# A change to a kernel

A Trainium2 kernel in raw Bass. Each change is traced through the code before it is run; then its result is given, and at the end why.

## The inputs

From the reference program:

~~~python
D_MODEL = 1024
BATCH = 1
SEQ = 1024
DEPTH = 1
ROPE_THETA = 500000.0
NORM_EPS = 1e-6
NEG_INF = -1e30
BLK = 128
A_HEADS = 8
HEAD_DIM = 64
A_ROT_DIM = HEAD_DIM // 4
DIL_PATTERNS = ((128, 1), (512, 4), (2048, 16))
A_WIDTH = A_HEADS * HEAD_DIM
B_HEADS = 8
MLA_Q_RANK = 256
MLA_KV_RANK = 128
MLA_NOPE = 64
MLA_ROPE = 32
MLA_V = 64
B_WIDTH = B_HEADS * MLA_V
MIX_WIDTH = A_WIDTH + B_WIDTH
IN_SPLITS = (A_WIDTH, A_WIDTH, A_WIDTH, MLA_Q_RANK, MLA_KV_RANK, MLA_ROPE)
IN_WIDTH = sum(IN_SPLITS)
PEER_HEADS = 8
PEER_NKEYS = 128
PEER_EXPERTS = PEER_NKEYS * PEER_NKEYS
PEER_QDIM = 256
PEER_TOPK = 16
PEER_CHUNK = 128
kernel_name = "hybrid_dilated_mla_peer_layer"
_drawn_inputs = setup_inputs
def setup_inputs(seed: int = 0) -> dict:
    key = jax.random.key(seed)
    ks = jax.random.split(key, 17)
    nrm = lambda k, shape, scale: jax.random.normal(k, shape, jnp.float32) * scale
    gain = lambda k, shape: 1.0 + 0.02 * jax.random.normal(k, shape, jnp.float32)
    x = jax.random.normal(ks[0], (BATCH, SEQ, D_MODEL), jnp.float32)
    offset = jax.random.randint(ks[1], (BATCH, 1), 0, 1024, dtype=jnp.int32)
    positions = (jnp.arange(SEQ, dtype=jnp.int32)[None, :] + offset).astype(jnp.int32)
    return {
        "x": x,
        "positions": positions,
        "g_mix": gain(ks[2], (DEPTH, D_MODEL)),
        "w_in": nrm(ks[3], (DEPTH, D_MODEL, IN_WIDTH), D_MODEL ** -0.5),
        "g_cq": gain(ks[4], (DEPTH, MLA_Q_RANK)),
        "w_uq": nrm(ks[5], (DEPTH, MLA_Q_RANK, B_HEADS * (MLA_NOPE + MLA_ROPE)), MLA_Q_RANK ** -0.5),
        "g_ckv": gain(ks[6], (DEPTH, MLA_KV_RANK)),
        "w_ukv": nrm(ks[7], (DEPTH, MLA_KV_RANK, B_HEADS * (MLA_NOPE + MLA_V)), MLA_KV_RANK ** -0.5),
        "w_out": nrm(ks[8], (DEPTH, MIX_WIDTH, D_MODEL), MIX_WIDTH ** -0.5),
        "g_ffn": gain(ks[9], (DEPTH, D_MODEL)),
        "w_pq": nrm(ks[10], (DEPTH, D_MODEL, PEER_HEADS * PEER_QDIM), D_MODEL ** -0.5),
        "sub_keys": nrm(ks[11], (DEPTH, PEER_HEADS, 2, PEER_NKEYS, PEER_QDIM // 2), (PEER_QDIM // 2) ** -0.5),
        "u_emb": nrm(ks[12], (DEPTH, PEER_EXPERTS, D_MODEL), D_MODEL ** -0.5),
        "v_emb": nrm(ks[13], (DEPTH, PEER_EXPERTS, D_MODEL), PEER_HEADS ** -0.5),
        "g_final": gain(ks[14], (D_MODEL,)),
    }
def setup_inputs(seed=0):
    import zlib
    import numpy as np
    out = dict(_drawn_inputs(seed))
    spreads = {}
    factors = {'g_mix': 4.135, 'g_cq': 7.603, 'g_ckv': 4.954, 'g_final': 8.261, 'g_ffn': 8.0}
    for name, (base, spread) in spreads.items():
        noise = np.random.default_rng([zlib.crc32(name.encode()), seed]).standard_normal(out[name].shape)
        drawn = base * np.exp(spread * noise) if base else spread * noise
        out[name] = __import__('jax').numpy.asarray(drawn.astype(out[name].dtype))
    for name, factor in factors.items():
        out[name] = (out[name] * factor).astype(out[name].dtype)
    return out
~~~

## The kernel

This version passes the check below. Parts that the changes do not touch are left out, as marked.

~~~python
from contextlib import ExitStack
import concourse.bass as bass
from concourse import mybir
P = 128
SEQ = 1024
D = 1024
NT = SEQ // P
KD = D // P
BANK = 512
HA, EA, ROT_A = 8, 64, 16
HM, NOPE, ROPE, VM = 8, 64, 32, 64
EM = NOPE + ROPE
# ... lines 13 to 24 left out
PH, NKEY, PQ, TOPK = 8, 128, 256, 16
HALFQ = PQ // 2
RUN = [TOPK // (a + 1) for a in range(TOPK)]
RUN_AT = [sum(RUN[:a]) for a in range(TOPK)]
NC_ = sum(RUN)
NEXP = NKEY * NKEY
SPT = 3
# ... lines 32 to 37 stand in the diff
BIG = 1e30
ONE = 1
LOWEST = -3.0e38
# ... lines 41 to 50 left out
        self.eng, self.sem, self.n = eng, sem, 0
# ... lines 52 to 65 left out
def open_counts(nc, sems):
    with nc.Block() as block:
        @block.sync
        def _(sp):
            for s in sems:
                sp.sem_inc(s, ONE)
def clear_counts(nc, sems):
    with nc.Block() as block:
        @block.sync
        def _(sp):
            for s in sems:
                sp.sem_clear(s)
class Core:
    def __init__(self, nc, ctx, ins, out):
        self.nc, self.i, self.out = nc, ins, out
        self.sb = lambda name, shape, dt=f32, c=ctx: c.enter_context(nc.sbuf_tensor(name, shape, dt))
        self.ps = ctx.enter_context(nc.psum_tensor("psum", [P, 8, BANK], f32))
        self.res = self.sb("res", [P, NT, D])
        self.ident = self.sb("ident", [P, P])
        self.act_own, self.dve_own = (ctx.enter_context(nc.semaphore(n)) for n in ("act_own", "dve_own"))
        dram = lambda name, shape: nc.dram_tensor(name, shape, f32, kind="Internal").ap()
        self.scr_a = dram("scr_a", [SEQ, C_AT])
        self.scr_m = dram("scr_m", [SEQ, SM_W])
# ... lines 89 to 94 stand in the diff
        sb = lambda name, shape, dt=f32: ctx.enter_context(self.nc.sbuf_tensor(name, shape, dt))
        sem = lambda name: ctx.enter_context(self.nc.semaphore(name))
        return sb, sem
def column(v, n):
    return v.rearrange("(k p) -> p k", p=P)
def project_in(core):
    nc, ps, res = core.nc, core.ps, core.res
    I = core.i
    with ExitStack() as ctx:
        sb, sem = core.scope(ctx)
        w_in = sb("w_in", [P, KD, IN_W])
        w_uq = sb("w_uq", [P, 2, UQ_W])
        w_ukv = sb("w_ukv", [P, UKV_W])
        g_mix = sb("g_mix", [P, KD])
# ... lines 109 to 151 left out
        def _(sp):
            def load_x(n):
                sp.dma_start(res[:, 2 * n:2 * n + 2, :], x_v[:, 2 * n:2 * n + 2, :]).then_inc(x_in[n], 16)
            sp.dma_start(core.ident[:, :], I["c_ident"]).then_inc(mix_in, 16)
            load_x(0)
            for c in range(4):
                sp.dma_start(w_in[:, :, c * BANK:c * BANK + width(c)],
                             w_v[:, :, c * BANK:c * BANK + width(c)]).then_inc(w_in_in[c], 16)
# ... lines 160 to 176 left out
        def _(act):
            own = Own(act, core.act_own)
            with nc.allow_non_contiguous_dma(reason="gains and positions as columns"):
                act.dma_start(g_mix[:, :], column(I["g_mix"][0], KD)).then_inc(mix_in, 16)
# ... lines 181 to 245 left out
        def _(dve):
# ... lines 247 to 254 left out
            def normalise(n, k):
                if not isinstance(n, int):
                    dve.wait_ge(xT_done, ONE + n * 2 - 1 + k)
                nc.vector.tensor_scalar(xn[:, k, :], res[:, bass.ts(n * 2 + k, 1), :].rearrange("p o d -> p (o d)"),
                                        rstd[:, k:k + 1], None, ALU.mult).then_inc(xn_ready, 1)
            def gain(n, k):
                dve.wait_ge(xT_done, ONE + n * 2 + k + 1)
                nc.vector.tensor_tensor(
                    hT[:, k, :, :], ps[:, 0:2, :].rearrange("p b (j t) -> p (b j) t", t=P),
                    g_mix[:, :].rearrange("p (j o) -> p j o", o=1).to_broadcast([P, KD, P]),
                    ALU.mult).then_inc(hT_ready, 1)
# ... lines 266 to 320 left out
            def gain_c(n, k):
                dve.wait_ge(cnT_done, ONE + n * 2 + k + 1)
                nc.vector.tensor_tensor(
                    cT[:, k, :, :], ps[:, 6 + k, 0:3 * P].rearrange("p (j t) -> p j t", t=P),
                    g_c[:, :].rearrange("p (j o) -> p j o", o=1).to_broadcast([P, 3, P]),
                    ALU.mult).then_inc(cT_ready, 1)
# ... lines 327 to 418 left out
def attend(core, mix, mask, group, heads, dim, scr, q_at, k_at, v_at, mix_at):
    nc, ps = core.nc, core.ps
    ev = EA
    N = NT * 2
    with ExitStack() as ctx:
        sb, sem = core.scope(ctx)
# ... lines 425 to 441 left out
        scale = float(dim) ** -0.5
# ... lines 443 to 542 left out
        def copy_fill(eng, it, n):
# ... lines 544 to 546 left out
            if what == "qk":
                dst = (qT, kT)[z][:, x, c * BANK:(c + 1) * BANK]
                src = ps[0:dim, 4 + n % 2, :]
                s = -scale if z == 0 else 1.0
                if n % 2 == 0:
                    nc.scalar.activation(dst, src, ACT.Copy, scale=s).then_inc(done, 1)
                else:
                    nc.vector.tensor_scalar_mul(dst, src, s).then_inc(done, 1)
            else:
                eng.wait_ge(pv_done, ONE + (it * N + x - 1 if x else it * N))
                dst = pT[:, x % 2, z:z + c, :]
                src = ps[:, 4 + n % 2, 0:c * P].rearrange("p (j t) -> p j t", t=P)
                if n % 2 == 0:
                    nc.scalar.activation(dst, src, ACT.Copy).then_inc(done, 1)
                else:
                    nc.vector.tensor_copy(dst, src).then_inc(done, 1)
# ... lines 563 to 589 left out
        def _(dve):
            own = Own(dve, core.dve_own)
            with dve.Fori(0, heads // 2) as it:
                for kind, x in order:
# ... lines 594 to 611 left out
                    else:
# ... lines 613 to 615 left out
                        nc.vector.tensor_scalar(mix[:, i, bass.ds(it * (2 * ev) + (mix_at + k * ev), ev)],
                                                ps[:, 6 + b, 0:ev], rden[:, x:x + 1], None, ALU.mult).then_inc(o_out, 1)
                own.restart()
def project_out(core, mix, w_out, w_out_in, hn_hi, hn_lo):
    nc, ps, res = core.nc, core.ps, core.res
    with ExitStack() as ctx:
        sb, sem = core.scope(ctx)
# ... lines 623 to 653 left out
        def _(sp):
            sp.dma_start(g[:, :], core.i["g_ffn"].to_broadcast([P, D])).then_inc(g_in, 16)
# ... lines 656 to 726 left out
        def _(dve):
# ... lines 728 to 738 left out
            def normalise(n, k):
# ... lines 740 to 747 left out
                nc.vector.scalar_tensor_tensor(out=hn[:, k, :], in0=row(res, n, k), scalar=rstd[:, k:k + 1],
                                               in1=g[:, :], op0=ALU.mult, op1=ALU.mult).then_inc(hn_ready, 1)
# ... lines 750 to 780 left out
def route(core, hn_hi, hn_lo, slotT, eid, eidT, sgate):
    nc, ps = core.nc, core.ps
    NS = PH * TOPK
    QT = 4
    NQ = NT // QT
    HALF = TOPK // 2
    NEAR = [HALF // (a + 1) for a in range(HALF)]
    NEAR_AT = [sum(NEAR[:a]) for a in range(HALF)]
    NN = sum(NEAR)
    with ExitStack() as ctx:
        sb, sem = core.scope(ctx)
        w_raw = sb("w_raw", [P, KD, PQ])
        w_hi = sb("w_hi", [P, KD, PQ], f32r)
        w_lo = sb("w_lo", [P, KD, PQ], f32r)
# ... lines 795 to 802 left out
        pair = sb("pair", [P, NT, NC_])
        number = sb("number", [P, NT, NC_])
        best = sb("best", [P, NT, TOPK])
        at_u = sb("at_u", [P, NT, TOPK], u32)
# ... lines 807 to 813 stand in the diff
        expert_i = sb("expert_i", [P, NDT, TOPK], i32)
        key_i = sb("key_i", [P, 2, NDT, TOPK], i32)
        slot = sb("slot", [P, 3, NDT, NS])
# ... lines 817 to 820 left out
        iota_in, parked = sem("iota_in"), sem("parked")
        w_pq_in = sem("w_pq_in")
        keys_in = [sem(f"keys_in{b}") for b in range(2)]
        hi_made, lo_made, kT_done, kT_ready = sem("wpq_hi_made"), sem("wpq_lo_made"), sem("kT_done"), sem("kT_ready")
        q_done, q_out, sc_done, sc_out, ranked = (sem(x) for x in ("q_done", "q_out", "sc_done", "sc_out", "ranked"))
        keys_ranked, number_ready, hit_ready, found_ready, summed = (sem(x) for x in (
            "keys_ranked", "number_ready", "hit_ready", "found_ready", "summed"))
# ... lines 828 to 834 stand in the diff
        @block.sync
        def _(sp):
# ... lines 837 to 842 stand in the diff
                    sp.dma_start(w_raw[:, :, :], w_v[:, :, bass.ds(it * (2 * PQ) + b * PQ, PQ)]).then_inc(w_pq_in, 16)
# ... lines 844 to 853 stand in the diff
                    pe.wait_ge(kT_ready, ONE + it * 2 + b)
                    for z in range(2):
                        last = nc.tensor.transpose(ps[:, 2, z * NKEY:(z + 1) * NKEY], keys[:, b, z, :], core.ident[:, :])
                    last.then_inc(kT_done, 1)
                    pe.wait_ge(hi_made, ONE + it * 2 + b + 1)
                    pe.wait_ge(lo_made, ONE + it * 2 + b + 1)
                    for z in range(2):
                        cs = slice(z * HALFQ, (z + 1) * HALFQ)
                        for half in range(2):
                            pe.wait_ge(q_out, ONE + (it * 8 + b * 4 + z * 2 + half - 1 if b or z or half else it * 8))
                            ts = slice(half * BANK, (half + 1) * BANK)
                            terms = [(w, x, j) for w, x in ((w_hi, hn_hi), (w_hi, hn_lo), (w_lo, hn_hi)) for j in range(KD)]
                            for n, (w, x, j) in enumerate(terms):
# ... lines 867 to 872 stand in the diff
                        pe.wait_ge(sc_out, ONE + it * 4 + b * 2 + z)
                        for i in range(NT):
# ... lines 875 to 880 stand in the diff
            last.then_inc(eidT_done, 1)
            for i in range(NDT):
                if i >= 2:
                    pe.wait_ge(slotT_ready, i - 1)
                for z in range(3):
                    last = nc.tensor.transpose(ps[:, i % 2, z * P:(z + 1) * P], slot[:, z, i, :], core.ident[:, :])
# ... lines 887 to 893 stand in the diff
                                     ACT.Copy).then_inc(kT_ready, 1)
                for z in range(2):
                    for half in range(2):
# ... lines 897 to 902 stand in the diff
                for z in range(2):
                    act.wait_ge(sc_done, ONE + h * 2 + z + 1)
                    if not first:
# ... lines 906 to 916 stand in the diff
            act.dma_start(core.scr_lo, hn_lo[:, :, T0:].bitcast(f32)).then_inc(parked, 16)
            head(0, 0, first=True)
            with act.Fori(0, NH2 - 1) as it:
                head(it * 2 + 1, 1)
# ... lines 921 to 926 stand in the diff
            for i in range(NDT):
                act.wait_ge(slotT_done, i + 1)
                nc.scalar.activation(slotT[:, :, i, :], ps[:, i % 2, 0:3 * P].rearrange("p (z t) -> p z t", z=3),
                                     ACT.Copy).then_inc(slotT_ready, 1)
        def pair_sums(eng, own, dst, src):
            for a in range(8):
                own.mark(eng.tensor_tensor(dst[:, :, RUN_AT[a]:RUN_AT[a] + RUN[a]],
                                           src[:, 0, :, a:a + 1].to_broadcast([P, NT, RUN[a]]),
                                           src[:, 1, :, 0:RUN[a]], ALU.add))
            own.mark(eng.tensor_tensor(dst[:, :, RUN_AT[8]:], src[:, 0, :, 8:16],
                                       src[:, 1, :, 0:1].to_broadcast([P, NT, 8]), ALU.add))
            own.sync()
        def near_sums(eng, own):
            for a in range(HALF):
# ... lines 941 to 945 left out
        def _(pool):
            own = Own(pool, own_p)
            with pool.Fori(0, NH2) as it:
                for b in range(2):
                    pool.wait_ge(keys_ranked, ONE + it * 2 + b + 1)
                    pool.wait_ge(found_ready, ONE + (it * 2 + b) * NQ)
                    near_sums(nc.gpsimd, own)
                    pair_sums(nc.gpsimd, own, number, top_key)
                    pool.sem_inc(number_ready, 1)
# ... lines 955 to 964 stand in the diff
                        pool.sem_inc(found_ready, 1)
                own.restart()
        @block.vector
        def _(dve):
# ... lines 969 to 988 left out
            for a in range(HALF):
                own.mark(nc.vector.tensor_copy(
                    iotas[0][:, NEAR_AT[a]:NEAR_AT[a] + NEAR[a], :],
                    iota_f[:, RUN_AT[a]:RUN_AT[a] + NEAR[a]].rearrange("p (c o) -> p c o", o=1)
                    .to_broadcast([P, NEAR[a], HALF])))
            own.restart()
            dve.wait_ge(hi_made, ONE + 1)
            nc.vector.tensor_tensor(w_lo[:, :, :], w_raw[:, :, :], w_hi[:, :, :].bitcast(f32), ALU.subtract
                                    ).then_inc(lo_made, 1)
            def look(h, q):
                if not isinstance(h, int) or h * NQ + q >= 2:
                    dve.wait_ge(found_ready, ONE + h * NQ + q - 1)
                for z in range(2):
                    c = (NN, NC_)[z]
                    nc.vector.tensor_tensor(
                        hits[z][:, q % 2, :, :, :],
                        at[:, q * QT:(q + 1) * QT, z * HALF:(z + 1) * HALF].rearrange("p i (o k) -> p i o k", o=1)
                        .to_broadcast([P, QT, c, HALF]),
                        iotas[z][:, :, :].rearrange("p (o c) k -> p o c k", o=1).to_broadcast([P, QT, c, HALF]),
# ... lines 1008 to 1014 stand in the diff
                fold(far, NC_ // 2, NC_ // 2)
                fold(near_f, NN // 2, NN // 2)
                own.sync()
                fold(far, 12, 13)
                nc.vector.tensor_reduce(expert[:, q * QT:(q + 1) * QT, 0:HALF],
                                        near_f[:, :, 0:NN // 2, :].rearrange("p i c k -> p i k c"), AX, ALU.add
                                        ).then_inc(summed, 1)
                own.sync()
                nc.vector.tensor_reduce(expert[:, q * QT:(q + 1) * QT, HALF:],
                                        far[:, :, 0:13, :].rearrange("p i c k -> p i k c"), AX, ALU.add
                                        ).then_inc(summed, 1)
            def finish_gates(h):
# ... lines 1027 to 1029 left out
                scale = den[:, :].rearrange("p (i o) -> p i o", o=1).to_broadcast([P, NT, TOPK])
# ... lines 1031 to 1035 left out
            def finish_keys(h):
                total(h, 1)
                dve.wait_ge(summed, ONE + (h + 1) * (2 * NQ))
# ... lines 1039 to 1046 left out
            def head(h, b, first=False, split_next=True):
                for z in range(2):
                    dve.wait_ge(sc_out, ONE + h * 2 + z + 1)
                    dve.sem_inc(held, 1)
                    best16(top[:, z, :, :], top_u[:, z, :, :], sc[:, z, :, :], rest)
                    dve.sem_inc(ranked, 1)
                    if z == 0 and split_next:
                        dve.wait_ge(hi_made, ONE + h + 2)
                        nc.vector.tensor_tensor(w_lo[:, :, :], w_raw[:, :, :], w_hi[:, :, :].bitcast(f32),
                                                ALU.subtract).then_inc(lo_made, 1)
# ... lines 1057 to 1083 left out
def spread_gates(core, slotT):
    nc, ps = core.nc, core.ps
    OCT = 8
    TU = BANK // NKEY
    NB = OCT // TU
    BUFS = 2
    PS_BUFS = 4
    PER_TILE = P // OCT
# ... lines 1092 to 1098 stand in the diff
        first = sb("first", [P, BUFS, OCT, NKEY])
        second = sb("second", [P, BUFS, OCT, NKEY])
        iota_f = sb("iota_g", [P, NKEY])
        iota = sb("iota_gb", [P, NKEY, OCT], bf16)
        keysT = sb("slot_keys", [P, 2, TD], bf16)
        iota_in = sem("iota_in_g")
        iota_ready, keys_ready = sem("iota_ready_g"), sem("keys_ready_g")
        ones_ready, first_ready, second_act, second_dve = (sem(x) for x in (
# ... lines 1107 to 1112 stand in the diff
            if value > 0:
                eng.wait_ge(sem_, value)
        @block.sync
        def _(sp):
            sp.dma_start(iota_f[:, :], core.i["c_iota"]).then_inc(iota_in, 16)
            dst = core.scr_g.rearrange("j i t -> i j t")
            for tile in range(NDT):
                sp.wait_ge(gates_out, (tile + 1) * PER_TILE)
                sp.dma_start(dst[:, :, tile * P:(tile + 1) * P], gates[tile % 2][:, :, :]).then_inc(sent[tile % 2], 16)
# ... lines 1122 to 1124 left out
        def _(dve):
# ... lines 1126 to 1128 left out
            nc.vector.tensor_copy(keysT[:, :, :], flat[:, 0:2, :]).then_inc(keys_ready, 1)
            dve.wait_ge(iota_ready, 1)
            dve.wait_ge(keys_ready, 1)
            for n in range(NOCT):
# ... lines 1133 to 1143 left out
                nc.vector.tensor_tensor(
                    first[:, b, :, :].rearrange("p t i -> p i t"), one1[:, b, :, :],
                    flat[:, 2, n * OCT:(n + 1) * OCT].rearrange("p (o t) -> p o t", o=1)
                    .to_broadcast([P, NKEY, OCT]), ALU.mult).then_inc(first_ready, 1)
# ... lines 1148 to 1151 left out
        def _(pe):
            for n in range(NOCT):
                b, bank = n % BUFS, NB * (n % PS_BUFS)
# ... lines 1155 to 1163 left out
        def _(act):
            def widen(n):
# ... lines 1166 to 1168 left out
                nc.scalar.activation(second[:, b, 0:ON_ACT, :], one2[:, b, :, 0:ON_ACT].rearrange("p i t -> p t i"),
                                     ACT.Copy).then_inc(second_act, 1)
            def copy_out(n):
                tile, q, bank = n // PER_TILE, n % PER_TILE, NB * (n % PS_BUFS)
                if q == 0:
                    need(act, sent[tile % 2], 16 * (tile // 2))
                act.wait_ge(spread_done, n + 1)
                nc.scalar.activation(
                    gates[tile % 2][:, :, q * OCT:(q + 1) * OCT].rearrange("p j (u t) -> p j u t", u=NB),
                    ps[:, bank:bank + NB, :].rearrange("p u (j t) -> p j u t", t=TU), ACT.Copy).then_inc(gates_out, 1)
# ... lines 1179 to 1182 left out
                copy_out(n)
def run_experts(core, eid, eidT, sgate):
    nc, ps, res = core.nc, core.ps, core.res
# ... lines 1186 to 1193 stand in the diff
    NS = SPT * P
    QUAD = 32
    QUADS = P // QUAD
# ... lines 1197 to 1200 left out
    STEPS = (SPT + 1) * P // NG
    SPAN = P // STEPS
    assert SPAN * STEPS == P and STEPS == 2 * QUADS
    with ExitStack() as ctx:
        sb, new_sem = core.scope(ctx)
        made = []
        def sem(name):
            made.append(new_sem(name))
            return made[-1]
        hn_hi, hn_lo = sb("hn_hi_e", [P, KD, TD], f32r), sb("hn_lo_e", [P, KD, TD], f32r)
        u_raw, v_raw = sb("u_raw", [P, CH, D]), sb("v_raw", [P, CH, D])
        w = sb("w", [P, CH, TD])
        u_hi, u_lo = sb("u_hi", [P, CH, KD, P], f32r), sb("u_lo", [P, CH, KD, P], f32r)
# ... lines 1214 to 1224 stand in the diff
        u_hi_ready, u_lo_ready, act_done, gelu_ready = (sem(x) for x in (
            "u_hi_ready", "u_lo_ready", "act_done", "gelu_ready"))
        w_ready, w_hi_ready, w_lo_ready, v_hi_ready, v_lo_ready = (sem(x) for x in (
            "w_ready", "w_hi_ready", "w_lo_ready", "v_hi_ready", "v_lo_ready"))
# ... lines 1229 to 1232 left out
        clear_counts(nc, made)
        block = ctx.enter_context(nc.Block())
        v_v = core.i["v_rows"].rearrange("(i j) d -> j i d", j=NKEY)
# ... lines 1236 to 1241 stand in the diff
            return SPAN * (tile + 1) + 1
        def sum_step(m):
            return opens(m // P) * STEPS + m % P
# ... lines 1245 to 1247 left out
            return [tile for tile in range(SPT) if g == SPAN * (tile + 1)]
        def closes(g):
            return [tile for tile in range(SPT) if g == opens(tile) + SPAN]
# ... lines 1251 to 1265 stand in the diff
                    need(sp, v_lo_ready, (g - 1) * CH + c + 1)
                    sp.dma_start(v_raw[:, c, :], v_v[g * CH + c]).then_inc(v_in[c], 16)
            def load_rows(tile):
                need(sp, dot_ready, tile * P)
                sp.dma_start(rows[:, :], core.scr_rows[:, tile, :]).then_inc(rows_in, 16)
            def load_tail(tile):
                need(sp, tail_out, 16 * tile)
# ... lines 1273 to 1276 left out
            load_u(0, 0)
            load_u(0, 1)
            load_rows(0)
            sp.dma_start(hn_hi[:, :, :].bitcast(f32), core.scr_hi).then_inc(hn_in, 16)
            sp.dma_start(hn_lo[:, :, :].bitcast(f32), core.scr_lo).then_inc(hn_in, 16)
# ... lines 1282 to 1308 left out
        def _(pool):
            pool.memset(strip[:, :, :], 0.0).then_inc(strip_zero, 1)
            due = {sum_step(m): m for m in range(NS)}
            for n in range(sum_step(NS - 1) + 1):
                if n < NS:
                    need(pool, dot_ready, n - U_RING + 1)
                    pool.indirect_dma_start(u_slot(n % U_RING), None, core.i["u_rows"],
                                            bass.IndirectOffsetOnAxis(eid[:, n // P, n % P:n % P + 1], 0)
                                            ).then_inc(u_row_in[n % U_RING], 16)
                if n in due:
                    m = due[n]
                    need(pool, sums_done, (m - V_RING) // QUADS + 1)
                    t = token(m)
                    pool.indirect_dma_start(v_ring[:, m % V_RING, :], None, core.i["v_rows"],
                                            bass.IndirectOffsetOnAxis(eidT[:, m // P, t:t + 1], 0)
                                            ).then_inc(v_row_in[m % V_RING], 16)
# ... lines 1325 to 1335 stand in the diff
                    for m, (x, y, j) in enumerate(terms):
                        last = nc.tensor.matmul(ps[:, a, 0:COLS], x[:, c, j, :], y[:, j, a * COLS:(a + 1) * COLS],
                                                start=m == 0, stop=m == len(terms) - 1)
                last.then_inc(act_done, 1)
            def out(g, fills):
                b = g % 2
                pe.wait_ge(w_hi_ready, (g + 1) * CH)
                pe.wait_ge(w_lo_ready, (g + 1) * CH)
                pe.wait_ge(v_hi_ready, (g + 1) * CH)
                pe.wait_ge(v_lo_ready, (g + 1) * CH)
                for f in fills:
                    i, half = f // 2, f % 2
                    F = g * FILLS + f
                    need(pe, added, F - OUT_BANKS + 1)
                    terms = [(x, y, c) for c in range(CH) for x, y in ((w_hi, v_hi), (w_hi, v_lo), (w_lo, v_hi))]
# ... lines 1351 to 1389 left out
            for g in range(NG):
# ... lines 1391 to 1396 left out
                catch_up(g * STEPS + QUADS - 1)
                out(g, range(FILLS // 2, FILLS))
            catch_up(sum_step(NS - 1))
# ... lines 1400 to 1414 stand in the diff
                    act.wait_ge(w_ready, g * CH + c + 1)
                    need(act, out_done, (g - 1) * FILLS)
                    nc.scalar.activation(w_hi[:, g % 2, c, :], w[:, c, :], ACT.Copy).then_inc(w_hi_ready, 1)
            def copy_v(g, c):
                act.wait_ge(v_in[c], 16 * (g + 1))
                need(act, out_done, g * FILLS)
                nc.scalar.activation(v_hi[:, c, :], v_raw[:, c, :], ACT.Copy).then_inc(v_hi_ready, 1)
            def tile_gelu(tile):
                act.wait_ge(dot_ready, (tile + 1) * P)
                nc.scalar.activation(dots[:, tile % 2, :], dots[:, tile % 2, :], ACT.Gelu).then_inc(row_gelu, 1)
            def chunk(g, c):
                gelu(g, c)
                copy_u(g + 1, c)
                copy_w(g, c)
            copy_u(0, 0)
            copy_u(0, 1)
            chunk(0, 0)
            chunk(0, 1)
            for g in range(NG):
# ... lines 1434 to 1436 left out
                copy_v(g, 1)
                chunk(g + 1, 0)
                chunk(g + 1, 1)
# ... lines 1440 to 1453 stand in the diff
                if g < NG:
                    dve.wait_ge(w_hi_ready, g * CH + c + 1)
                    nc.vector.tensor_tensor(w_lo[:, g % 2, c, :], w[:, c, :], w_hi[:, g % 2, c, :].bitcast(f32),
                                            ALU.subtract).then_inc(w_lo_ready, 1)
            def split_v(g, c):
                dve.wait_ge(v_hi_ready, g * CH + c + 1)
                nc.vector.tensor_tensor(v_lo[:, c, :], v_raw[:, c, :], v_hi[:, c, :].bitcast(f32), ALU.subtract
                                        ).then_inc(v_lo_ready, 1)
            def add(g, f):
# ... lines 1463 to 1467 left out
                r = res[:, i, half * BANK:(half + 1) * BANK]
# ... lines 1469 to 1554 left out
            dve.wait_ge(added, NG * FILLS)
            dve.wait_ge(sums_added, SPT)
def finish(core):
    nc, res = core.nc, core.res
    with ExitStack() as ctx:
        sb, sem = core.scope(ctx)
# ... lines 1561 to 1568 left out
        def _(sp):
            sp.dma_start(res[:, 0:SPT, :], core.scr_h).then_inc(rows_back, 16)
            sp.dma_start(g[:, :], core.i["g_final"].rearrange("(o d) -> o d", o=1).to_broadcast([P, D])).then_inc(g_in, 16)
# ... lines 1572 to 1590 left out
        def _(dve):
# ... lines 1592 to 1598 left out
            for i in range(NT):
                nc.vector.scalar_tensor_tensor(out=res[:, i, :], in0=res[:, i, :], scalar=rstd[:, i:i + 1],
                                               in1=g[:, :], op0=ALU.mult, op1=ALU.mult).then_inc(y_ready, 1)
def layer(nc, ins, out):
    with ExitStack() as ctx, ExitStack() as outer:
        core = Core(nc, ctx, ins, out)
        project_in(core)
        with ExitStack() as mid:
            sb, sem = core.scope(mid)
# ... lines 1608 to 1622 left out
            hn_hi, hn_lo = (hidden.enter_context(nc.sbuf_tensor(n, [P, KD, SEQ], f32r, side="right"))
                            for n in ("hn_hi", "hn_lo"))
            project_out(core, mix, w_out, w_out_in, hn_hi, hn_lo)
        with ExitStack() as peer:
# ... lines 1627 to 1630 left out
            slotT = slots.enter_context(nc.sbuf_tensor("slotT", [P, 3, NDT, P], f32))
# ... lines 1632 to 1677 left out
~~~

## The check

Each version is built for the chip and then run in the instruction-level simulator with its race detector on. The run must end, and the outputs must be finite and agree with the reference within bounds. A version can fail by a data race, a semaphore race, a deadlock, NaN or inf, wrong values, a read of memory that it has not written, or a refusal by the build. The simulator fills memory that was never written with NaN and refuses most reads of bytes that still belong to an earlier tile.

## Change 1, to the kernel above

~~~diff
--- before.py
+++ after.py
@@ -32,6 +32,10 @@
 T0 = SPT * P
 TD = SEQ - T0
 NDT = NT - SPT
+PRE = 16
+PRE_STEP, PRE_AT = 8, 3
+ACT_BANKS = (TD + BANK - 1) // BANK
+ACT_COLS = TD // ACT_BANKS
 TWO_PI_HI = 6.28125
 TWO_PI_LO = 1.9353071795864769e-3
 ROUND = 12582912.0
@@ -89,6 +93,7 @@
         self.scr_hi = dram("scr_hi", [P, KD, TD])
         self.scr_lo = dram("scr_lo", [P, KD, TD])
         self.scr_rows = dram("scr_rows", [P, SPT, D])
+        self.scr_act = dram("scr_act", [PRE, P, TD])
         self.scr_h = dram("scr_h", [P, SPT, D])
         self.scr_g = dram("scr_g", [NKEY, NKEY, TD])
     def scope(self, ctx):
@@ -807,7 +812,12 @@
         at = sb("at", [P, NT, TOPK], bf16)
         near = sb("near", [P, NT, NN])
         hits = [sb(f"hit{z}", [P, 2, QT, (NN, NC_)[z], HALF], bf16) for z in range(2)]
-        founds = [sb(f"found{z}", [P, 2, QT, (NN, NC_)[z], HALF]) for z in range(2)]
+        founds = [sb(f"found{z}", [P, QT, (NN, NC_)[z], HALF]) for z in range(2)]
+        u_raw = sb("u_raw_r", [P, D])
+        u_hi, u_lo = sb("u_hi_r", [P, D], f32r), sb("u_lo_r", [P, D], f32r)
+        minus = sb("minus_ident", [P, P], f32r)
+        flat = slotT[:, :, :, :].rearrange("p z i t -> p (z i t)")
+        gelus = [flat[:, m * TD:(m + 1) * TD] for m in range(2)]
         iotas = [sb(f"iota_p{z}", [P, (NN, NC_)[z], HALF], bf16) for z in range(2)]
         iota_f = sb("iota_f", [P, NC_])
         expert = sb("expert", [P, NT, TOPK])
@@ -828,7 +838,10 @@
         centred, ex_ready, slot_ready, slotT_done, slotT_ready = (sem(x) for x in (
             "centred", "ex_ready", "slot_ready", "slotT_done", "slotT_ready"))
         held, own_p = sem("dve_held_r"), sem("pool_own_r")
-        open_counts(nc, (w_pq_in, *keys_in, hi_made, lo_made, kT_done, kT_ready, q_done, q_out, sc_done, sc_out, ranked,
+        u_in, u_hi_ready, low_done, u_lo_ready, act_done, gelu_ready, minus_ready = (sem(x + "_r") for x in (
+            "u_in", "u_hi_ready", "low_done", "u_lo_ready", "act_done", "gelu_ready", "minus_ready"))
+        gelu_sent = [sem(f"gelu_sent{m}") for m in range(2)]
+        open_counts(nc, (u_in, u_hi_ready, low_done, u_lo_ready, act_done, gelu_ready, *gelu_sent, w_pq_in, *keys_in, hi_made, lo_made, kT_done, kT_ready, q_done, q_out, sc_done, sc_out, ranked,
                          keys_ranked, number_ready, hit_ready, found_ready, summed, centred, ex_ready))
         block = ctx.enter_context(nc.Block())
         NH2 = PH // 2
@@ -837,6 +850,10 @@
             w_v = core.i["w_pq"].rearrange("l (k p) n -> p (l k) n", p=P)
             k_v = core.i["sub_keys"].rearrange("l h z n c -> n (l h) z c")
             sp.dma_start(iota_f[:, :], core.i["c_iota"][:, 0:NC_]).then_inc(iota_in, 16)
+            def load_u(it, b, m):
+                sp.wait_ge(low_done, ONE + it * 8 + b * 4 + m * 2)
+                sp.dma_start(u_raw[:, :], core.i["uT"][bass.ds(it * (4 * PRE_STEP) + (b * 2 + m) * PRE_STEP + PRE_AT, 1), :, :]
+                             .rearrange("o p d -> p (o d)")).then_inc(u_in, 16)
             with sp.Fori(0, NH2) as it:
                 for b in range(2):
                     sp.wait_ge(lo_made, ONE + it * 2 + b)
@@ -844,10 +861,37 @@
                     sp.wait_ge(kT_done, ONE + (it * 2 + b - 1 if b else it * 2))
                     sp.dma_start(keys[:, b, :, :], k_v[:, bass.ts(it * 2 + b, 1), :, :].rearrange("n o z c -> n (o z) c")
                                  ).then_inc(keys_in[b], 16)
+                    load_u(it, b, 0)
+                    load_u(it, b, 1)
             sp.wait_ge(iota_in, 16)
             sp.wait_ge(parked, 32)
+            for m in range(2):
+                sp.wait_ge(gelu_sent[m], ONE + 16 * PRE // 2)
         @block.tensor
         def _(pe):
+            def early(k):
+                pe.wait_ge(u_hi_ready, ONE + k + 1)
+                for part, bank in ((0, 3), (1, 7)):
+                    if part:
+                        pe.wait_ge(gelu_ready, ONE + k)
+                    else:
+                        pe.wait_ge(u_lo_ready, ONE + k * 2)
+                    cs = slice(part * BANK, (part + 1) * BANK)
+                    nc.tensor.matmul(ps[:, bank, :], core.ident[:, :], u_raw[:, cs], start=True, stop=False)
+                    nc.tensor.matmul(ps[:, bank, :], minus[:, :], u_hi[:, cs], start=False, stop=True
+                                     ).then_inc(low_done, 1)
+                for a in range(ACT_BANKS):
+                    ts = slice(T0 + a * ACT_COLS, T0 + (a + 1) * ACT_COLS)
+                    if a:
+                        pe.wait_ge(u_lo_ready, ONE + k * 2 + 2)
+                    terms = [(x, y, j) for x, y in ((u_hi, hn_hi), (u_hi, hn_lo), (u_lo, hn_hi)) for j in range(KD)]
+                    for n, (x, y, j) in enumerate(terms):
+                        if x is u_lo and j == 0:
+                            pe.wait_ge(u_lo_ready, ONE + k * 2 + 2)
+                        last = nc.tensor.matmul(ps[:, 6 + a, 0:ACT_COLS], x[:, j * P:(j + 1) * P], y[:, j, ts],
+                                                start=n == 0, stop=n == len(terms) - 1)
+                last.then_inc(act_done, 1)
+            pe.wait_ge(minus_ready, 1)
             with pe.Fori(0, NH2) as it:
                 for b in range(2):
                     pe.wait_ge(keys_in[b], ONE + it * 16 + 16)
@@ -867,6 +911,8 @@
                                 last = nc.tensor.matmul(ps[:, half, :], w[:, j, cs], x[:, j, ts],
                                                         start=n == 0, stop=n == len(terms) - 1)
                             last.then_inc(q_done, 1)
+                        if z == 0:
+                            early(it * 4 + b * 2)
                     pe.wait_ge(kT_ready, ONE + it * 2 + b + 1)
                     for z in range(2):
                         pe.wait_ge(q_out, ONE + it * 8 + b * 4 + z * 2 + 2)
@@ -875,6 +921,7 @@
                             last = nc.tensor.matmul(ps[:, 4 + i // 4, (i % 4) * P:(i % 4 + 1) * P],
                                                     qT[:, z, i * P:(i + 1) * P], keysT[:, z, :], start=True, stop=True)
                         last.then_inc(sc_done, 1)
+                    early(it * 4 + b * 2 + 1)
             pe.wait_ge(slot_ready, 1)
             for i in range(SPT):
                 last = nc.tensor.transpose(ps[:, 2, i * P:(i + 1) * P], eid_f[:, i, :], core.ident[:, :])
@@ -887,7 +934,26 @@
                 last.then_inc(slotT_done, 1)
         @block.scalar
         def _(act):
+            def copy_u(h, m):
+                act.wait_ge(u_in, ONE + h * 32 + m * 16 + 16)
+                act.wait_ge(act_done, ONE + h * 2 + m)
+                nc.scalar.activation(u_hi[:, :], u_raw[:, :], ACT.Copy).then_inc(u_hi_ready, 1)
+            def copy_low(h, m):
+                for part, bank in ((0, 3), (1, 7)):
+                    act.wait_ge(low_done, ONE + h * 4 + m * 2 + part + 1)
+                    nc.scalar.activation(u_lo[:, part * BANK:(part + 1) * BANK], ps[:, bank, :], ACT.Copy
+                                         ).then_inc(u_lo_ready, 1)
+            def gelu(h, m):
+                act.wait_ge(act_done, ONE + h * 2 + m + 1)
+                act.wait_ge(gelu_sent[m], ONE + h * 16)
+                nc.scalar.activation(gelus[m].rearrange("p (a t) -> p a t", a=ACT_BANKS), ps[:, 6:6 + ACT_BANKS, 0:ACT_COLS],
+                                     ACT.Gelu).then_inc(gelu_ready, 1)
+                act.wait_ge(gelu_ready, ONE + h * 2 + m + 1)
+                k = h * 2 + m
+                dst = core.scr_act[k] if isinstance(k, int) else core.scr_act[bass.ds(k, 1), :, :].rearrange("o p t -> p (o t)")
+                act.dma_start(dst, gelus[m]).then_inc(gelu_sent[m], 16)
             def head(h, b, first=False, split_next=True):
+                copy_u(h, 0)
                 act.wait_ge(kT_done, ONE + h + 1)
                 act.wait_ge(sc_done, ONE + h * 2)
                 nc.scalar.activation(keysT[:, :, :], ps[:, 2, 0:2 * NKEY].rearrange("p (z n) -> p z n", z=2),
@@ -897,6 +963,10 @@
                         act.wait_ge(q_done, ONE + h * 4 + z * 2 + half + 1)
                         nc.scalar.activation(qT[:, z, half * BANK:(half + 1) * BANK], ps[:, half, :],
                                              ACT.Copy).then_inc(q_out, 1)
+                    if z == 0:
+                        copy_low(h, 0)
+                        gelu(h, 0)
+                        copy_u(h, 1)
                 if split_next:
                     act.wait_ge(w_pq_in, ONE + h * 16 + 32)
                     nc.scalar.activation(w_hi[:, :, :], w_raw[:, :, :], ACT.Copy).then_inc(hi_made, 1)
@@ -906,11 +976,14 @@
                         act.wait_ge(ranked, ONE + h * 2 + z - 1)
                     nc.scalar.activation(sc[:, z, :, :], ps[:, 4:6, :].rearrange(
                         "p b (i n) -> p (b i) n", n=NKEY), ACT.Copy).then_inc(sc_out, 1)
+                copy_low(h, 1)
+                gelu(h, 1)
                 if not first:
                     exponentials(h)
             def exponentials(heads):
                 act.wait_ge(centred, ONE + heads)
                 nc.scalar.activation(ex[:, :, :], ex[:, :, :], ACT.Exp).then_inc(ex_ready, 1)
+            nc.scalar.activation(minus[:, :], core.ident[:, :], ACT.Copy, scale=-1.0).then_inc(minus_ready, 1)
             act.wait_ge(w_pq_in, ONE + 16)
             nc.scalar.activation(w_hi[:, :, :], w_raw[:, :, :], ACT.Copy).then_inc(hi_made, 1)
             act.dma_start(core.scr_hi, hn_hi[:, :, T0:].bitcast(f32)).then_inc(parked, 16)
@@ -921,6 +994,8 @@
                 head(it * 2 + 2, 0)
             head(PH - 1, 1, split_next=False)
             exponentials(PH)
+            for m in range(2):
+                act.wait_ge(gelu_sent[m], ONE + 16 * PRE // 2)
             act.wait_ge(eidT_done, 1)
             nc.scalar.activation(eidT[:, :, :], ps[:, 2, 0:SPT * P].rearrange("p (i t) -> p i t", i=SPT), ACT.Copy
                                  ).then_inc(eidT_ready, 1)
@@ -955,10 +1030,10 @@
                     for q in range(NQ):
                         n = (it * 2 + b) * NQ + q
                         pool.wait_ge(hit_ready, ONE + n * 2 + 2)
-                        pool.wait_ge(summed, ONE + (n * 2 - 2 if q else n * 2))
+                        pool.wait_ge(summed, ONE + n * 2)
                         for z, src in ((0, near), (1, number)):
                             own.mark(nc.gpsimd.tensor_tensor(
-                                founds[z][:, q % 2, :, :, :], hits[z][:, q % 2, :, :, :],
+                                founds[z][:, :, :, :], hits[z][:, q % 2, :, :, :],
                                 src[:, q * QT:(q + 1) * QT, :].rearrange("p i (c o) -> p i c o", o=1)
                                 .to_broadcast([P, QT, (NN, NC_)[z], HALF]), ALU.mult))
                         own.sync()
@@ -1008,7 +1083,7 @@
                         ALU.is_equal).then_inc(hit_ready, 1)
             def total(h, q):
                 dve.wait_ge(found_ready, ONE + h * NQ + q + 1)
-                near_f, far = (founds[z][:, q % 2, :, :, :] for z in range(2))
+                near_f, far = (founds[z][:, :, :, :] for z in range(2))
                 def fold(t, keep, at):
                     own.mark(nc.vector.tensor_tensor(t[:, :, 0:keep, :], t[:, :, 0:keep, :], t[:, :, at:at + keep, :],
                                                      ALU.add))
@@ -1092,7 +1167,11 @@
     NOCT = TD // OCT
     ON_ACT = 4
     with ExitStack() as ctx:
-        sb, sem = core.scope(ctx)
+        sb, new_sem = core.scope(ctx)
+        made = []
+        def sem(name):
+            made.append(new_sem(name))
+            return made[-1]
         gates = [sb(f"gates{k}", [P, NKEY, P]) for k in range(2)]
         one1 = sb("one1", [P, BUFS, NKEY, OCT], bf16)
         one2 = sb("one2", [P, BUFS, NKEY, OCT], bf16)
@@ -1107,6 +1186,7 @@
             "ones_ready", "first_ready", "second_act", "second_dve"))
         spread_done, gates_out = sem("spread_done"), sem("gates_out")
         sent = [sem(f"gates_sent{k}") for k in range(2)]
+        clear_counts(nc, made)
         block = ctx.enter_context(nc.Block())
         flat = slotT[:, :, :, :].rearrange("p z i t -> p z (i t)")
         def need(eng, sem_, value):
@@ -1186,8 +1266,7 @@
     CH = 2
     NG = NKEY // CH
     FILLS = NDT * 2
-    ACTS = (TD + BANK - 1) // BANK
-    COLS = TD // ACTS
+    ACTS, COLS = ACT_BANKS, ACT_COLS
     OUT_AT = 2
     OUT_BANKS = 4
     SUM_AT = 6
@@ -1214,11 +1293,13 @@
         v_hi, v_lo = sb("v_hi", [P, CH, D], f32r), sb("v_lo", [P, CH, D], f32r)
         w_hi, w_lo = sb("w_hi2", [P, 2, CH, TD], f32r), sb("w_lo2", [P, 2, CH, TD], f32r)
         rows, tail = sb("rows", [P, D]), sb("tail", [P, D])
+        early = sb("early", [P, TD])
         u_more = sb("u_more", [P, U_RING - SPT, D]) if U_RING > SPT else None
         v_ring = sb("v_ring", [P, V_RING, D])
         dots, coefT = sb("dots", [P, 2, P]), sb("coefT", [P, P])
         strip = sb("strip", [P, 2, STRIP])
         hn_in, rows_in, tail_in, tail_out = sem("hn_in"), sem("rows_in"), sem("tail_in"), sem("tail_out")
+        early_in = sem("early_in")
         u_in, v_in, gate_in = ([sem(f"{x}{c}") for c in range(CH)] for x in ("u_in", "v_in", "gate_in"))
         u_row_in = [sem(f"u_row_in{r}") for r in range(U_RING)]
         v_row_in = [sem(f"v_row_in{r}") for r in range(V_RING)]
@@ -1236,6 +1317,15 @@
         def need(eng, sem_, value):
             if value > 0:
                 eng.wait_ge(sem_, value)
+        def place(n):
+            return n // PRE_STEP if n % PRE_STEP == PRE_AT and n // PRE_STEP < PRE else None
+        def reals(n):
+            return sum(place(m) is None for m in range(n))
+        def before(n):
+            n -= CH
+            while n >= 0 and place(n) is not None:
+                n -= CH
+            return n
         def u_slot(r):
             return res[:, r, :] if r < SPT else u_more[:, r - SPT, :]
         def opens(tile):
@@ -1251,15 +1341,21 @@
         @block.sync
         def _(sp):
             def load_u(g, c):
-                if g < NG:
-                    need(sp, u_hi_ready, (g - 1) * CH + c + 1)
-                    need(sp, u_lo_ready, (g - 1) * CH + c + 1)
-                    sp.dma_start(u_raw[:, c, :], core.i["uT"][g * CH + c]).then_inc(u_in[c], 16)
+                n = g * CH + c
+                if g < NG and place(n) is None:
+                    if before(n) >= 0:
+                        sp.wait_ge(u_hi_ready, reals(before(n)) + 1)
+                        sp.wait_ge(u_lo_ready, reals(before(n)) + 1)
+                    sp.dma_start(u_raw[:, c, :], core.i["uT"][n]).then_inc(u_in[c], 16)
             def load_gate(g, c):
                 if g < NG:
                     need(sp, w_hi_ready, (g - 1) * CH + c + 1)
                     need(sp, w_lo_ready, (g - 1) * CH + c + 1)
                     sp.dma_start(w[:, c, :], core.scr_g[g * CH + c]).then_inc(gate_in[c], 16)
+                    k = place(g * CH + c)
+                    if k is not None:
+                        need(sp, w_ready, (k - 1) * PRE_STEP + PRE_AT + 1 if k else 0)
+                        sp.dma_start(early[:, :], core.scr_act[k]).then_inc(early_in, 16)
             def load_v(g, c):
                 if g < NG:
                     need(sp, v_hi_ready, (g - 1) * CH + c + 1)
@@ -1325,11 +1421,11 @@
         @block.tensor
         def _(pe):
             def activations(g, c):
-                if g >= NG:
+                n = g * CH + c
+                if g >= NG or place(n) is not None:
                     return
-                n = g * CH + c
-                pe.wait_ge(u_hi_ready, n + 1)
-                pe.wait_ge(u_lo_ready, n + 1)
+                pe.wait_ge(u_hi_ready, reals(n) + 1)
+                pe.wait_ge(u_lo_ready, reals(n) + 1)
                 need(pe, w_ready, n)
                 terms = [(x, y, j) for j in range(KD) for x, y in ((u_hi, hn_hi), (u_hi, hn_lo), (u_lo, hn_hi))]
                 for a in range(ACTS):
@@ -1400,15 +1496,16 @@
         @block.scalar
         def _(act):
             def copy_u(g, c):
-                if g < NG:
-                    n = g * CH + c
-                    act.wait_ge(u_in[c], 16 * (g + 1))
-                    need(act, act_done, n - CH + 1)
+                n = g * CH + c
+                if g < NG and place(n) is None:
+                    act.wait_ge(u_in[c], 16 * sum(place(m) is None for m in range(c, n + 1, CH)))
+                    if before(n) >= 0:
+                        act.wait_ge(act_done, reals(before(n)) + 1)
                     nc.scalar.activation(u_hi[:, c, :, :], u_raw[:, c, :].rearrange("p (j e) -> p j e", e=P),
                                          ACT.Copy).then_inc(u_hi_ready, 1)
             def gelu(g, c):
-                if g < NG:
-                    act.wait_ge(act_done, g * CH + c + 1)
+                if g < NG and place(g * CH + c) is None:
+                    act.wait_ge(act_done, reals(g * CH + c) + 1)
                     nc.scalar.activation(ps[:, 0:ACTS, 0:COLS], ps[:, 0:ACTS, 0:COLS], ACT.Gelu).then_inc(gelu_ready, 1)
             def copy_w(g, c):
                 if g < NG:
@@ -1440,14 +1537,18 @@
         @block.vector
         def _(dve):
             def split_u(g, c):
-                if g < NG:
-                    dve.wait_ge(u_hi_ready, g * CH + c + 1)
+                if g < NG and place(g * CH + c) is None:
+                    dve.wait_ge(u_hi_ready, reals(g * CH + c) + 1)
                     nc.vector.tensor_tensor(u_lo[:, c, :, :], u_raw[:, c, :].rearrange("p (j e) -> p j e", e=P),
                                             u_hi[:, c, :, :].bitcast(f32), ALU.subtract).then_inc(u_lo_ready, 1)
             def gated(g, c):
                 if g < NG:
                     dve.wait_ge(gate_in[c], 16 * (g + 1))
-                    dve.wait_ge(gelu_ready, g * CH + c + 1)
+                    if place(g * CH + c) is not None:
+                        dve.wait_ge(early_in, 16 * (place(g * CH + c) + 1))
+                        nc.vector.tensor_tensor(w[:, c, :], early[:, :], w[:, c, :], ALU.mult).then_inc(w_ready, 1)
+                        return
+                    dve.wait_ge(gelu_ready, reals(g * CH + c) + 1)
                     half = w[:, c, :].rearrange("p (a t) -> p a t", a=ACTS)
                     nc.vector.tensor_tensor(half, ps[:, 0:ACTS, 0:COLS], half, ALU.mult).then_inc(w_ready, 1)
             def split_w(g, c):
~~~

### Trace

1. The hunks, in order.
- Constants: PRE=16, PRE_STEP=8, PRE_AT=3. SPT=3 gives T0=384, TD=640, NDT=5, so ACT_BANKS=2 and ACT_COLS=320.
- DRAM `scr_act` [16, P, 640] is added.
- `route` buffers: `founds` loses its factor of 2. `u_raw`, `u_hi`, `u_lo` and `minus` are new, and `gelus` alias `slotT`.
- `route` semaphores: ten are added, all opened by ONE except `minus_ready`.
- `route` sync: `load_u`. Tensor: `early`, in banks 3, 6, 7. Scalar: `copy_u`, `copy_low`, `gelu`, and the waits for `gelu_sent`.
- Pool: waits `summed` at n*2. DVE `total` reads the single `founds`.
- `spread_gates`: semaphores are collected and cleared.
- `run_experts`: `early` (2560 bytes), `early_in`, `place`/`reals`/`before`, and recounted waits on sync, PE, ACT and DVE.

2. Indices. The route load takes row `it*32 + (b*2+m)*8 + 3`. With k = it*4+b*2+m this is 8k+3: k=0 gives 3, k=7 gives 59, k=15 gives 123. `place(n)` returns n//8 for n%8==3, so 3→0, 59→7, 123→15. Every placed row is made once. `early` uses `x[:, j*P:(j+1)*P]` against `y[:, j, T0+a*320...]`. Experts use the `(j e)` view with e=128 against `scr_hi`, which is `hn_hi[:, :, T0:]`. The operands agree; only the summation order differs.

3. `u_raw` in route. Who may still be reading it when the DMA overwrites? `load_u` waits `low_done` at ONE+2k. Each `early` gives two increments, the second after the part 1 matmuls. Those follow `u_hi_ready`, so ACT's read is finished too. At k=0 the wait is ONE; at k=15 it is ONE+30. Only one load is in flight, so `u_in` is not shared by two live DMAs. ACT waits ONE+h*32+m*16+16, which is ONE+16(k+1). This closes.

4. `u_hi` and `u_lo`. `copy_u` waits `act_done` ONE+k, so the previous 48 matmuls are complete before `u_hi` changes. `copy_low` follows on the same engine, so `u_lo` is free as well. PE reads `u_hi` after ONE+k+1, and `u_lo` after `u_lo_ready` ONE+2k+2, tested at `x is u_lo and j == 0`.

5. Banks. Printed users in route are 0 and 1 (q), 2 (keys), 4 and 5 (scores).
- Bank 3: PE waits `u_lo_ready` ONE+2k, so both previous `copy_low` reads are over.
- Bank 7, part 1: PE waits `gelu_ready` ONE+k, so gelu k-1 has finished with 6 and 7. Bank 6 is written later in that stream.
- Bank 7, activations a=1: PE waits `u_lo_ready` ONE+2k+2, so `copy_low` part 1 has read it.
- Is a group cut by another `start`? Each of the groups in 3, 7, 6, 7 ends before the next starts there. The PSUM page of the Trainium skill makes `start` clear bits for its own bank only, so the q groups are untouched.

6. The low product. `ident` and `u_raw` are both f32; `minus` and `u_hi` are both f32r and written as f32r by ACT. Each output is 512 fp32, one bank. The sum is u_raw - u_hi, the same residual as a subtraction. `minus_ready` is waited before the loop. ACT may read PSUM and write SBUF, so `copy_low` is legal.

7. Does route deadlock? Head 0:
- SP loads w0, keys0, u0, then waits `low_done` ONE+2.
- ACT makes `w_hi`, DVE makes `w_lo`, and ACT does `copy_u(0,0)`.
- PE transposes the keys, does q for z=0, then `early(0)`. ACT drains q twice, then runs `copy_low`, `gelu`, `copy_u(0,1)`. Part 1 needs `gelu_ready` ONE, already met.
- `low_done` frees SP for u1, then w1 after `lo_made` ONE+1. ACT wants w1 (`w_pq_in` ONE+32) only after the second q drains, so no cycle.
- PE does the scores and `early(1)`; ACT copies both scores, then `copy_low(0,1)` and `gelu(0,1)`.
Head 1: `copy_u(1,0)` needs u2, which needs `low_done` ONE+4, already given. `early` comes before `exponentials` in ACT order and needs nothing from DVE beyond `lo_made`. PE head 7 behaves alike without the next split.

8. `gelus` on `slotT`. 2*640=1280 of 3*5*128=1920 elements. `gelu` waits `gelu_sent[m]` ONE+16h, so the previous DMA of that half has landed. The DMA is issued after `gelu_ready` ONE+k+1, so it does not overtake the ACT write. At h=7, k is the integer 14 or 15 and takes the static branch. The end waits ONE+128, eight sends per half, before ACT writes `slotT`. SP waits too, so `scr_act` is complete before later blocks.

9. `founds`, single buffer. Pool waits `summed` ONE+2n. Each `total` increments twice, and its folds are synced before the last reduce. Pool n therefore writes after `total` n-1 has finished. Possible cycle: does DVE need found n before total n-1? `look(n)` waits for n-1 founds, namely 0..n-2, and `look(n+1)` for 0..n-1. With `look n, look n+1, total n` for n even there is no cycle: found n needs total n-1, which `finish_keys` holds. The call order in lines 1057 to 1083 is left out, so that order is not confirmed.

10. Space in route. `founds` shrinks by 4*70*8*4=8960 bytes and 12800 are added, a growth of 3840. Printed or inferable items: res 32768, hn 65536, w 24576, slotT 7680, qT and sc about 16384, slot 7680, hits 8960, founds 8960, the new 12800, small arrays. They come to roughly 205 to 211 thousand, near 212992. `rest`, `ex` and others are left out, so the total cannot be formed. A real risk, not a finding.

11. Experts, counts. First trips for c=1: n=1, 3 (placed), 5. `before(5)`=1, `reals(1)+1`=2, so load 5 waits for the second `u_hi_ready` and `u_lo_ready`. `copy_u` for 5 waits `u_in[1]` 16*2=32, right as 3 never loads, and `act_done` 2. PE for 4 waits `reals(4)+1`=4; copies 0, 1, 2, 4 are four. For 127, `reals(127)+1`=112, and 128-16=112. `before(127)`=125, count 110. All increments run in n order.

12. Experts, PSUM and `early`. PE still waits `w_ready` n, and a placed chunk increments `w_ready` too, so banks 0 and 1 are drained. `early` for k=1 waits `w_ready` 4, which is gated(3). DVE waits `early_in` 16*(k+1) and the gate for the same chunk. SP issues both loads in one `load_gate`, whose first waits concern older chunks. `early` is written before its first read. Its 2560 bytes join unseen ring sizes.

13. Semaphores in `spread_gates`. `clear_counts` runs in its own block before any use, and `sem_` counts start at zero. Whether route's ten extra semaphores fit or come in clean depends on allocation that is not shown.

14. Weighing. No printed access is left unordered and no count disagrees. The riskiest new access is part 1 of the low product in bank 7, shared with activations and gelu. `pe.wait_ge(gelu_ready, ONE + k)` and the wait for `u_lo_ready` before a=1 close it. The open risks are SBUF room in route and experts, then the DVE order in left-out lines. The forecast is a pass, with a build refusal for space next.

Verdict before the run: it passes the check (chance of passing: 77 in 100).

### Result

The version passed the check. It also gave the right result on a Trainium2 chip.

## Why change 1 passed

A near version deadlocked:

~~~text
DeadlockException: Deadlock detected!
simulate(): machine quiescent with 42 timeline(s) still parked — deadlock:
  core 0 I-28862: parked on SemWait { wait: SyncWait { sync_type: semaphore, id: 212, ant_name: Some("low_done_r"), wait_mode: sem_ge_reg, wait_value: None, wait_reg: Some("SP_tmp_3777") }, receive_overhead_ns: 0 }
  core 0 I-28887: parked on SemWait { wait: SyncWait { sync_type: semaphore, id: 198, ant_name: Some("keys_ranked"), wait_mode: sem_ge_reg, wait_value: None, wait_reg: Some("Pool_tmp_4700") }, receive_overhead_ns: 8 }
[cut]
~~~

From that version to this one:

~~~diff
--- before.py
+++ after.py
@@ -857,5 +857,4 @@
             with sp.Fori(0, NH2) as it:
                 for b in range(2):
-                    load_u(it, b, 0)
                     sp.wait_ge(lo_made, ONE + it * 2 + b)
                     sp.dma_start(w_raw[:, :, :], w_v[:, :, bass.ds(it * (2 * PQ) + b * PQ, PQ)]).then_inc(w_pq_in, 16)
@@ -863,4 +862,5 @@
                     sp.dma_start(keys[:, b, :, :], k_v[:, bass.ts(it * 2 + b, 1), :, :].rearrange("n o z c -> n (o z) c")
                                  ).then_inc(keys_in[b], 16)
+                    load_u(it, b, 0)
                     load_u(it, b, 1)
             sp.wait_ge(iota_in, 16)
~~~

The easiest place to break was the order of loads on SP. For head h, `load_u(it, b, 0)` waits `low_done` at ONE+4h. That count is reached only when `early(it * 4 + b * 2 + 1)` of head h-1 has run, after that head's scores. The z=1 scores wait `sc_out`, and ACT gives that only after its `split_next` block, which waits `w_pq_in` at ONE+16(h-1)+32, the weight load of head h.

Here the `w_raw` load is issued before `load_u(it, b, 0)`. It waits only `lo_made` ONE+h, and the preceding `load_u(it, b, 1)` of head h-1 waits `low_done` ONE+4(h-1)+2, supplied by the early chunk between that head's q groups. ACT gets its weights, the scores finish, and `low_done` reaches 4h.

The near version put `load_u(it, b, 0)` first. SP waits for the late chunk, PE for `sc_out`, ACT for weights queued behind SP's wait. Its message shows SP parked on `low_done_r`. Pool on `keys_ranked` is likely downstream. The trip is not printed; by the counts it is h=1, wait ONE+4. The deciding rule is from the code: a wait on SP holds back every later load on that queue.

The trace in hindsight. The forecast was right. Step 7 decided it: it followed SP, ACT and PE through head 0 and placed w1 after u1. It did not state that w1 must also precede u2, the point on which the near version fails, and step 14 ranked bank 7 as the riskiest place instead.

Step 1, "ten are added", and step 13, "route's ten extra semaphores", are false: seven plus two `gelu_sent` make nine, eight of them opened. Step 7's claim that `early` "needs nothing from DVE beyond `lo_made`" is also false: after head 0, ACT waits `ranked`, which DVE raises, before its score copies, and the second `early` of a head needs the first of those copies (`sc_out`) and the `copy_low` that follows them.

Steps 9, 10 and 13 rested partly on left-out lines. The pass settles the doubts on SBUF room, DVE call order and semaphore state for this build.

To carry over. When a load with a completion wait is added to a queue that also feeds another engine, check for each trip whether that wait can be met before the loads queued behind it are issued.
